# A change to a kernel

A Trainium2 kernel in raw Bass. Each change is traced through the code before it is run; then its result is given, and at the end why.

## The inputs

From the reference program:

~~~python
D_MODEL = 1024
BATCH = 1
SEQ = 256
DEPTH = 1
D_MIX = D_MODEL
HEAD_DIM = 64
D_RWKV = D_MIX // 2
D_NSA = D_MIX - D_RWKV
RWKV_HEADS = D_RWKV // HEAD_DIM
NSA_Q_HEADS = D_NSA // HEAD_DIM
NSA_KV_HEADS = 2
NSA_GROUP = NSA_Q_HEADS // NSA_KV_HEADS
D_KV = NSA_KV_HEADS * HEAD_DIM
LORA_W = 64
LORA_A = 64
LORA_G = 128
RWKV_SIZES = (D_RWKV, D_RWKV, D_RWKV, LORA_W, LORA_A, LORA_G)
N_RWKV_COLS = sum(RWKV_SIZES)
CMP_BLOCK = 32
CMP_STRIDE = 16
CMP_HIDDEN = 256
SEL_BLOCK = 64
SEL_TOPK = 16
WINDOW = 512
Q_BLOCK = 128
NSA_SIZES = (D_NSA, D_KV, D_KV, D_KV, D_KV, D_KV, D_KV, 3 * NSA_Q_HEADS)
N_NSA_COLS = sum(NSA_SIZES)
N_IN = N_RWKV_COLS + N_NSA_COLS
D_FF = -(-8 * D_MODEL // (3 * 256)) * 256
NORM_EPS = 1e-6
GN_EPS = 64e-5
NEG = -1e30
BIG = 1e30
DEPTH_2 = 2
EPS = 1e-6
BLOCK_Q = 128
D_FF_2 = 2816
GLA_HEADS = 4
GLA_DK = 64
GLA_DV = 128
GLA_GATE_RANK = 16
GLA_GATE_NORMALIZER = 16.0
GLA_CHUNK = 64
FOX_HEADS = 8
FOX_DH = 64
DSA_HEADS = 16
DSA_DH = 64
def setup_inputs(seed=0):
    out = dict(first_inputs(seed))
    for name, value in second_inputs(seed + 1).items():
        if name != "x":
            out[name + "_2"] = value
    return out
def setup_inputs(seed=0):
    import zlib
    import numpy as np
    out = dict(_drawn_inputs(seed))
    spreads = {}
    factors = {'rwkv_k_k': 2.725,
     'rwkv_lnx_w': 2.933,
     'rwkv_lnx_b': 4.095,
     'nsa_pe_k': 5.528,
     'gla_b_gate_2': 5.475,
     'gla_norm_g_2': 3.893,
     'mla_kv_norm_g_2': 8.0,
     'final_norm_g_2': 2.73}
    for name, (base, spread) in spreads.items():
        noise = np.random.default_rng([zlib.crc32(name.encode()), seed]).standard_normal(out[name].shape)
        drawn = base * np.exp(spread * noise) if base else spread * noise
        out[name] = __import__('jax').numpy.asarray(drawn.astype(out[name].dtype))
    for name, factor in factors.items():
        out[name] = (out[name] * factor).astype(out[name].dtype)
    return out
~~~

## The kernel

This version passes the check below. Parts that the changes do not touch are left out, as marked.

~~~python
from contextlib import ExitStack
import numpy as np
import concourse.bass as bass
from concourse import mybir
F32 = mybir.dt.float32
F32R = mybir.dt.float32r
U8 = mybir.dt.uint8
ALU = mybir.AluOpType
ACT = mybir.ActivationFunctionType
AX = mybir.AxisListType
P = 128
T, D = 256, 1024
TT, KC = T // P, D // P
F = 2816
FC = F // P
HD = 64
# ... lines 17 to 26 left out
NSLOTS = 0
# ... lines 28 to 43 left out
IN_ITEMS = ([("col", 0), ("col", 1)] + [("col", b) for b in range(2, 6)] + [("zw", j) for j in range(4)]
            + [("za", j) for j in range(4)] + [("g", j) for j in range(4)] + [("col", b) for b in range(6, 22)]
            + [("tok", 0), ("tok", 1), ("gate", 0)])
# ... lines 47 to 58 stand in the diff
        def sb(name, shape, dt=F32):
            at[name] = nc.sbuf_base
            return ctx.enter_context(nc.sbuf_tensor(name, shape, dt))
        def over(name, shape, under, skip=0):
# ... lines 63 to 69 stand in the diff
                 "ynT_ps ynT_ev cmp_z cmp_h cmp_hact cmp_kv cmp_ready gates_ready gates_ps gate_tok "
# ... lines 71 to 84 left out
        small = sb("small", [P, 256])
        WK = 20480
        wk = sb("wk", [P, WK])
        ps = [ctx.enter_context(nc.psum_tensor(f"ps{i}", [P, 512], F32)) for i in range(8)]
# ... lines 89 to 99 left out
        ident = C("ident")
# ... lines 101 to 105 left out
        ss, rstd = small[:, 0:2], small[:, 2:4]
# ... lines 107 to 144 left out
        def att_units(kind):
            units = []
            for t in range(TT):
                K, tk = P * (t + 1), slice(t * P, (t + 1) * P)
# ... lines 149 to 177 left out
        gz, gab, gmn, gcs = W(6400, 2, T), W(6912, 2, T), W(7424, 2, T), W(7936, 2, T)
# ... lines 179 to 192 left out
        qiT = W(8192, 4, T)
        kiT = W(12288, 2, T)
        idxs = W(9472, 2, T)
        wtok = small[:, 208:224].rearrange("p (t h) -> p t h", t=2)
        selm = W(13568, 2, T)
        ckv = W(14080, 2, 256)
# ... lines 199 to 201 left out
        csc = W(9984, T)
        UN = {k: att_units(k) for k in ("nsa", "fox", "dsa")}
        UB = {"nsa": 0, "fox": len(UN["nsa"]), "dsa": len(UN["nsa"]) + len(UN["fox"])}
        IB, n = {}, 0
# ... lines 206 to 208 left out
        TN = {n: i for i, n in enumerate([0, 1, 3, 4, 5, 6, 7, 8])}
        MIX_OF = {0: 0, 4: 1, 7: 2}
        FFN_OF = {1: 0, 3: 1, 5: 2, 6: 3, 8: 4}
# ... lines 212 to 223 stand in the diff
                    sp.wait_ge(s[f"free{j}"], r + 1)
                    sp.dma_start(ring[:, j, :],
                                 wstream[bass.ds(r * RING + (RING + j), 1)].rearrange("a p n -> p (a n)")
                                 ).then_inc(s[f"land{j}"], 16)
# ... lines 228 to 236 stand in the diff
        def _(pe):
            def land(i):
                pe.wait_ge(s[f"land{i % RING}"], 16 * (i // RING + 1))
            def mm(o, l, r, start=True, stop=True):
                return pe.matmul(o, l, r, start=start, stop=stop, skip_group_check=True)
            def norm_T(n):
                k = TN[n]
                for t in range(TT):
                    pe.wait_ge(s["xn_ready"], 2 * n + t + 1)
# ... lines 246 to 250 left out
                if n in FFN_OF:
                    pe.wait_ge(s["uT_lo"], 4 * (FFN_OF[n] + 1))
# ... lines 253 to 256 left out
            def gate_up(j):
# ... lines 258 to 263 left out
                last.then_inc(s["gu_ps"], 1)
            def down(j, start, stop):
                for t in range(TT):
                    for half in range(2):
                        for n, (a, b) in enumerate(PASSES):
# ... lines 269 to 274 stand in the diff
                def step(c, r=0):
                    pe.wait_ge(s["lo_a"], r + (q + c + 1))
                    if q + c >= 2:
                        pe.wait_ge(s["h_ready"], r + (q + c - 1))
                    gate_up(c)
                    if c:
                        pe.wait_ge(s["lo_b"], r + (q + c))
                        pe.wait_ge(s["h_ready"], r + (q + c))
# ... lines 283 to 290 left out
                pe.wait_ge(s["lo_b"], q + FC)
                pe.wait_ge(s["h_ready"], q + FC)
                down(FC - 1, False, True)
            def out_proj(o, b):
                pe.wait_ge(s["mix_ready"], o + 1)
                for i in range(3):
                    land(b + i)
                    for c in range(3 * i, min(3 * i + 3, KC)):
                        w = slot(b + i)[:, (c % 3) * D:(c % 3 + 1) * D]
                        for t in range(TT):
# ... lines 301 to 306 stand in the diff
            def item(q):
                if q >= 4:
                    pe.wait_ge(s["item_ev"], q - 3)
                return ps[4 + q % 4]
            def col_block(bank, b, blk):
                i = b + blk // 3
                if blk % 3 == 0:
                    land(i)
                w = slot(i).rearrange("p (k f) -> p k f", k=KC)
                for k in range(KC):
                    last = mm(bank[:, 0:T], w[:, k, (blk % 3) * P:(blk % 3 + 1) * P], uT[:, k, :], k == 0, k == KC - 1)
                return last
            def tok_block(bank, i, t, lo, hi):
                w = slot(i).rearrange("p (k f) -> p k f", k=KC)
                for k in range(KC):
                    last = mm(bank[:, 0:hi - lo], uT[:, k, t * P:(t + 1) * P], w[:, k, lo:hi], k == 0, k == KC - 1)
                return last
            def freed(n, i):
                pe.wait_ge(s["item_ps"], n)
                pe.sem_inc(s[f"free{i % RING}"], 1)
# ... lines 327 to 486 left out
            def attention(kind, go, value, beside={}):
                units, b = UN[kind], UB[kind]
                n = len(units)
                if kind == "dsa":
                    pe.wait_ge(s["t5_in"], 16)
                pe.wait_ge(s[go], value)
                for i in range(n + 3):
                    if i in beside:
                        beside[i]()
                    if i < n:
                        u, a = b + i, units[i]
                        if u >= 3:
                            pe.wait_ge(s["max_ready"], u - 2)
                        o = ps[u % 3][:, 0:a["K"]]
                        if "head" in a:
                            h = a["head"]
                            mm(o, ident[0:8, h:h + 1].to_broadcast([8, P]), fneg[0:8, 0:a["K"]], True, False)
                            mm(o, fsum[0:8, a["tk"]], ident[0:8, h:h + 1].to_broadcast([8, a["K"]]), False, False)
                        if "t5" in a:
                            mm(o, C("reverse"), a["t5"], True, False)
                        mm(o, a["q"], a["k"], kind == "nsa", True).then_inc(s["S_ps"], 1)
                    if 2 <= i < n + 2:
                        u, a = b + i - 2, units[i - 2]
                        pe.wait_ge(s["p_ready"], u + 1)
                        if u >= 2:
                            pe.wait_ge(s["pT_ev"], u - 1)
                        for k in range(0, a["K"], P):
                            w = min(P, a["K"] - k)
                            last = pe.transpose(ps[3 + u % 2][0:w, k:k + P], Pp[:, u % 3, k:k + w], ident)
                        last.then_inc(s["pT_ps"], 1)
                    if i >= 3:
                        u, a = b + i - 3, units[i - 3]
                        pe.wait_ge(s["pT_ev"], u + 1)
                        if u % 8 == 0 and u >= 16:
                            pe.wait_ge(s["o_ready"], u // 8 - 1)
                        for k in range(0, a["K"], P):
                            w = min(P, a["K"] - k)
                            last = mm(ps[5 + u // 8 % 2][:, u % 8 * HD:(u % 8 + 1) * HD], PT[0:w, u % 2, k:k + P], a["v"][k // P],
                                      k == 0, k + P >= a["K"])
                        last.then_inc(s["o_ps"], 1)
            def even_in():
                b = BASE["even_in"]
                for n, it in enumerate(EVEN_ITEMS):
# ... lines 530 to 537 left out
                    elif it[0] == "gz":
                        if it[1] == 0:
                            pe.wait_ge(s["item_ev"], IB["even"] + 1)
# ... lines 541 to 543 left out
                    else:
# ... lines 545 to 547 left out
                        last = tok_block(bank, b + 5 + w, t, 0 if w else P, 3 * P)
                    last.then_inc(s["item_ps"], 1)
                    if (it[0] == "col" and it[1] % 3 == 2) or (it[0] == "tok" and it[1] == 1):
                        freed(q + 1, b + 5 + it[2] if it[0] == "tok" else b + it[1] // 3)
            def gla():
                pe.wait_ge(s["gla_k"], 1)
                for c in range(2):
                    last = pe.transpose(ps[2][:, c * P:(c + 1) * P], gkd[:, c, 0:P], ident)
                last.then_inc(s["tok_ps"], 1)
                for t in range(TT):
# ... lines 558 to 581 left out
            def odd_in():
                b = BASE["odd_in"]
# ... lines 584 to 607 stand in the diff
                    q = IB["ukv"] + n
# ... lines 609 to 615 left out
                    else:
                        _, t, half = it
# ... lines 618 to 620 left out
                        for c in range(2):
                            last = mm(bank[:, :], cT[:, c, t * P:(t + 1) * P], w[:, c, half * 512:(half + 1) * 512],
                                      c == 0, c == 1)
# ... lines 624 to 635 stand in the diff
                    for half in range(2):
                        for c in range(4):
                            last = pe.transpose(ps[4 * t * 0 + 2 * t + half][:, c * P:(c + 1) * P],
                                                odsa[:, t, (4 * half + c) * P:(4 * half + c + 1) * P], ident)
                        last.then_inc(s["oT_ps"], 1)
            pe.wait_ge(s["first_loaded"], 16)
# ... lines 642 to 668 stand in the diff
                for c in range(4):
# ... lines 670 to 684 stand in the diff
        def _(act):
            cnt = {}
            ready = dict.fromkeys(names, 0)
            def A(ins, name="a_step", n=1):
                cnt[name] = cnt.get(name, 0) + n
                ins.then_inc(s[name], n)
                act.wait_ge(s[name], cnt[name])
            def gain(n):
                if n >= 2:
# ... lines 694 to 704 stand in the diff
                if n in MIX_OF:
# ... lines 706 to 710 left out
                if n in FFN_OF:
                    f, k = FFN_OF[n], TN[n]
                    hi_a(f, 0)
                    for i in range(4):
                        act.wait_ge(s["xT_ps"], 4 * k + i + 1)
                        c0, t = 4 * (i % 2), i // 2
                        act.copy(uT_r[0][:, c0:c0 + 4, t * P:(t + 1) * P],
                                 ps[4 + i][:, :].rearrange("p (c n) -> p c n", c=4)).then_inc(s["uT_hi"], 1)
            def hi_a(f, c, r=0, rr=0):
# ... lines 720 to 724 left out
            def hi_b(f, c, r=0):
# ... lines 726 to 840 left out
            def attention(kind):
                units, b = UN[kind], UB[kind]
                n = len(units)
                for i in range(n + 2):
                    if i < n:
                        u, a = b + i, units[i]
                        act.wait_ge(s["max_ready"], u + 1)
                        if u >= 3:
                            act.wait_ge(s["pT_ps"], u - 2)
                        if u % 8 == 0 and u >= 16:
                            act.wait_ge(s["o_ready"], u // 8 - 1)
                        act.activation(Pp[:, u % 3, 0:a["K"]], SS[:, u % 3, 0:a["K"]], ACT.Exp, scale=-1.0,
                                       bias=nmax[:, u % 4:u % 4 + 1],
                                       accum_out=den[:, u % 16:u % 16 + 1]).then_inc(s["p_ready"], 1)
                    if i >= 2:
                        u, a = b + i - 2, units[i - 2]
                        act.wait_ge(s["pT_ps"], u + 1)
                        if u >= 2:
                            act.wait_ge(s["o_ps"], u - 1)
                        w = min(P, a["K"])
                        nn = P * -(-a["K"] // P)
                        act.copy(PT[0:w, u % 2, 0:nn], ps[3 + u % 2][0:w, 0:nn]).then_inc(s["pT_ev"], 1)
            def even_in():
                for n, it in enumerate(EVEN_ITEMS):
# ... lines 865 to 876 left out
                    elif it[0] == "col":
# ... lines 878 to 886 left out
                        else:
                            if j == 12:
                                act.wait_ge(s["pads_ready"], 4)
                            for g in range(2):
                                r = slice(g * HD, (g + 1) * HD)
                                A(act.copy(fkT[r, j - 12, g, :], bank[r, :]), "item_ev" if g else "a_step")
                    else:
# ... lines 894 to 905 stand in the diff
                        tk = slice(t * P, (t + 1) * P)
                        i = 2 * c + t
                        act.activation(gE1[:, c, tk], gcs[:, c, tk], ACT.Exp, scale=1 / 16.0,
                                       bias=small[:, 64 + i:65 + i]).then_inc(s["e_ready"], 1)
                        act.activation(gE2[:, c, tk], gcs[:, c, tk], ACT.Exp, scale=-1 / 16.0,
                                       bias=small[:, 72 + i:73 + i]).then_inc(s["e_ready"], 1)
                act.activation(small[:, 80:82], small[:, 84:86], ACT.Exp, scale=1 / 16.0).then_inc(s["e_ready"], 1)
# ... lines 913 to 918 left out
            def odd_in():
                for n, it in enumerate(ODD_ITEMS):
                    q = IB["odd"] + n
                    act.wait_ge(s["item_ps"], q + 1)
# ... lines 923 to 947 stand in the diff
                    bk = ps[4 + q % 4]
                    if it[0] == "kh":
                        for g in range(2):
                            r = slice(g * HD, (g + 1) * HD)
# ... lines 952 to 963 stand in the diff
            act.dma_start(W(5120, MASKS), masks_in).then_inc(s["masks_loaded"], 16)
            gain(1)
# ... lines 966 to 995 stand in the diff
        @block.gpsimd
        def _(gp):
            cnt = {}
            def G(ins, name="g_step"):
                cnt[name] = cnt.get(name, 0) + 1
                ins.then_inc(s[name], 1)
                gp.wait_ge(s[name], cnt[name])
            def rsqrt(o, i, scale, eps, name):
                n = i.shape[1]
# ... lines 1005 to 1012 stand in the diff
            gp.wait_ge(s["first_loaded"], 16)
# ... lines 1014 to 1019 stand in the diff
            gp.wait_ge(s["item_ps"], IB["in"] + len(IN_ITEMS))
            G(gp.memset(AA4[3], 0.0))
            gp.wait_ge(s["ab_ready"], 1)
            for k in range(3):
                G(gp.memset(AA4[k], 0.0), "id_ready")
# ... lines 1025 to 1033 stand in the diff
            G(gp.memset(gA, 0.0), "id_ready")
            G(gp.memset(gS, 0.0), "id_ready")
# ... lines 1036 to 1043 stand in the diff
            gp.wait_ge(s["xT_ps"], 4 * TN[7] + 4)
# ... lines 1045 to 1050 stand in the diff
        def _(v):
            cnt = {}
            def V(ins, name="v_step"):
                cnt[name] = cnt.get(name, 0) + 1
                ins.then_inc(s[name], 1)
# ... lines 1056 to 1065 stand in the diff
                        v.wait_ge(s["xT_ps"], 4 * k + 2 * t + 2)
                        V(v.tensor_copy(uT[:, 4:8, t * P:(t + 1) * P],
                                        ps[5 + 2 * t][:, :].rearrange("p (c n) -> p c n", c=4)), "uT_v")
                if n in FFN_OF:
                    f = FFN_OF[n]
                    lo_a(f, 0)
                    for i in range(4):
                        v.wait_ge(s["uT_hi"], 4 * f + i + 1)
                        c0, t = 4 * (i % 2), i // 2
                        v.tensor_tensor(uT_r[1][:, c0:c0 + 4, t * P:(t + 1) * P],
                                        ps[4 + i][:, :].rearrange("p (c n) -> p c n", c=4),
                                        uT_r[0][:, c0:c0 + 4, t * P:(t + 1) * P].bitcast(F32),
                                        ALU.subtract).then_inc(s["uT_lo"], 1)
            def lo_a(f, c, r=0):
                q, i = FC * f, BASE[f"ffn{f}"] + c
                v.wait_ge(s["hi_a"], r + (q + c + 1))
                v.tensor_tensor(w_gu[:, c % 2, 1, :], slot(i)[:, 0:2 * D], w_gu[:, c % 2, 0, :].bitcast(F32),
                                ALU.subtract).then_inc(s["lo_a"], 1)
            def lo_b(f, c, r=0):
                q, i = FC * f, BASE[f"ffn{f}"] + c
                v.wait_ge(s["hi_b"], r + (q + c + 1))
                v.tensor_tensor(w_dn[:, c % 2, 1, :], slot(i)[:, 2 * D:3 * D], w_dn[:, c % 2, 0, :].bitcast(F32),
# ... lines 1088 to 1099 stand in the diff
                    n = q + c
                    v.wait_ge(s["silu_ready"], r + (n + 1))
                    h, hr = sg[:, c % 2, :], h_r[:, c % 2, :, :]
                    v.tensor_tensor(h, h, ps[4 + c % 2][:, T:2 * T], ALU.mult).then_inc(s["h_mul"], 1)
                    v.wait_ge(s["h_mul"], r + (n + 1))
                    if n >= 2:
                        v.wait_ge(s["down_done"], r + (n - 1))
                    v.tensor_copy(hr[:, 0, :], h).then_inc(s["h_hi"], 1)
                    v.wait_ge(s["h_hi"], r + (n + 1))
                    v.tensor_tensor(hr[:, 1, :], h, hr[:, 0, :].bitcast(F32), ALU.subtract).then_inc(s["h_ready"], 1)
# ... lines 1110 to 1117 left out
                with v.Fori(0, 4 * LOOPS, 4) as r:
                    for j in range(4):
# ... lines 1120 to 1127 stand in the diff
                dst = [lora[:, 0, :], lora[:, 1, :]] + [m[:, j, :] for m in (pk, pr, pv) for j in range(4)]
                def shift(js):
                    for j in js:
                        v.wait_ge(s["item_ev"], IB["in"] + order[j] + 1)
# ... lines 1132 to 1134 left out
                        v.sem_inc(s["raw_free"], 1)
# ... lines 1136 to 1138 left out
                v.wait_ge(s["masks_ready"], 1)
# ... lines 1140 to 1237 left out
            def attention(kind, beside={}):
                units, b = UN[kind], UB[kind]
                n = len(units)
                def result(grp):
                    v.wait_ge(s["o_ps"], 8 * (grp + 1))
                    V(v.reciprocal(rden, den[:, grp % 2 * 8:grp % 2 * 8 + 8]))
                    g = grp - b // 8
                    o = ps[5 + grp % 2][:, :].rearrange("p (h n) -> p h n", h=8)
                    if kind == "nsa":
                        t, br = g // 3, g % 3
                        V(v.tensor_tensor(rden, rden, gtok[:, t, br:24:3], ALU.mult))
                        dst = onsa[:, t, :]
                    elif kind == "fox":
                        br, dst = 0, ofox[:, g, :]
                    else:
                        br, dst = 0, odsa[:, g // 2, g % 2 * 512:(g % 2 + 1) * 512]
                    dst = dst.rearrange("p (h n) -> p h n", h=8)
                    r = rden.unsqueeze(2).to_broadcast([P, 8, HD])
                    if br:
                        V(v.tensor_tensor(obr, o, r, ALU.mult))
                        V(v.tensor_tensor(dst, dst, obr, ALU.add), "o_ready")
                    else:
                        V(v.tensor_tensor(dst, o, r, ALU.mult), "o_ready")
                for i in range(n):
                    if i in beside:
                        beside[i]()
                    u, a = b + i, units[i]
                    K = a["K"]
                    v.wait_ge(s["S_ps"], u + 1)
                    if u >= 3:
                        v.wait_ge(s["p_ready"], u - 2)
                    V(v.tensor_tensor_reduce(SS[:, u % 3, 0:K], ps[u % 3][:, 0:K], a["dist"], -a["scale"], 3e38,
                                             ALU.add, ALU.min, nmax[:, u % 4:u % 4 + 1]), "max_ready")
                    if i % 8 == 4 and i > 8:
                        result(u // 8 - 1)
                result((b + n) // 8 - 1)
            def mix_T(n0, c0):
                for t in range(TT):
                    v.wait_ge(s["oT_ps"], n0 + t + 1)
                    V(v.tensor_copy(yT[:, c0:c0 + 4, t * P:(t + 1) * P],
# ... lines 1278 to 1284 stand in the diff
                V(v.tensor_tensor(gmn, gmn, gab, ALU.subtract))
# ... lines 1286 to 1337 left out
            def odd_in():
# ... lines 1339 to 1342 left out
                for t in range(TT):
                    K = P * (t + 1)
                    for h in range(8):
                        n = 8 * t + h
                        v.wait_ge(s["idx_relu"], n + 1)
                        rl, sc = idxs[:, n % 2, 0:K], score[:, 0:K]
                        if h:
                            V(v.scalar_tensor_tensor(sc, rl, wtok[:, t, h:h + 1], sc, ALU.mult, ALU.add), "idx_acc")
                        else:
                            V(v.tensor_scalar(sc, rl, wtok[:, t, h:h + 1], None, ALU.mult), "idx_acc")
                    causal = C("causal", P * (1 - t), P * (1 - t) + K)
                    V(v.tensor_tensor(sc, sc, causal, ALU.add))
                    for r in range(TOPK // 8):
                        V(v.max(small[:, 152:160], sc))
                        V(v.match_replace(sc, small[:, 152:160], sc, -3e38))
                    V(v.tensor_scalar(sc, sc, -2e38, NEG, ALU.is_gt, ALU.mult))
# ... lines 1359 to 1389 stand in the diff
                    v.wait_ge(s["oT_ps"], 4 + 2 * t + half + 1)
# ... lines 1391 to 1398 stand in the diff
def column_blocks(w, cols, width=3 * P):
    cols = np.concatenate([cols, np.full((-len(cols)) % width, -1)])
# ... lines 1401 to 1408 left out
    return list(np.concatenate([g, u, down.reshape(FC, P, D)], axis=2))
# ... lines 1410 to 1415 left out
def lay_out(i):
# ... lines 1417 to 1434 left out
    e_cols = np.concatenate([r(0, 512), 1024 + r(512), 1552 + r(1024), 512 + r(512), 2576 + r(512)])
# ... lines 1436 to 1442 stand in the diff
    slots += [padded(uk), padded(uv)]
    slots += row_blocks(i["odd_w_out_2"][0])
    slots += ffn2(1, 1)
    wstream = np.stack(slots)
    assert wstream.shape == (NSLOTS, P, SLOT)
    gains = [i["norm1_g"][0], i["norm2_g"][0], i["norm_f_g"]] + [i["norm_g_2"][a, b] for a in range(2) for b in range(3)]
    gains = np.concatenate(gains + [i["final_norm_g_2"]])
    gains = np.ascontiguousarray(np.broadcast_to(gains, (P, gains.size)))
# ... lines 1451 to 1490 left out
def kernel(**inputs):
# ... lines 1492 to 1496 left out
    scratch = nc.dram_tensor("t5_row", (16, 384), F32, kind="Internal").ap()
# ... lines 1498 to 1501 left out
~~~

## The check

Each version is built for the chip and then run in the instruction-level simulator with its race detector on. The run must end, and the outputs must be finite and agree with the reference within bounds. A version can fail by a data race, a semaphore race, a deadlock, NaN or inf, wrong values, a read of memory that it has not written, or a refusal by the build. The simulator fills memory that was never written with NaN and refuses most reads of bytes that still belong to an earlier tile.

## Change 1, to the kernel above

~~~diff
--- before.py
+++ after.py
@@ -47,12 +47,13 @@
 EVEN_ITEMS = ([("small", 0)] + [("col", b) for b in range(4)] + [("gz", 0), ("gz", 1)]
               + [("col", b) for b in range(4, 16)]
               + [("tok", t, n) for n in range(3) for t in range(TT)])
-ODD_ITEMS = ([("col", b) for b in range(13)] + [("ckv", t) for t in range(TT)] + [("small", t) for t in range(TT)])
+ODD_ITEMS = ([("ki", 0)] + [("ckv", t) for t in range(TT)] + [("small", t) for t in range(TT)]
+             + [("qi", j) for j in range(4)] + [("q", j) for j in range(8)])
 UKV_ITEMS = [("kh", j) for j in range(8)] + [("vh", t, n) for t in range(TT) for n in range(2)]
 FIRST = COL["reverse"][0]
 RWKV_UNITS = 16
 QUADS = RWKV_UNITS // 4
-def build(nc, x_in, wstream, gains, consts_in, masks_in, scratch, out):
+def build(nc, x_in, wstream, gains, consts_in, masks_in, scratch, out, upto=99):
     ctx = ExitStack()
     with ctx:
         at = {}
@@ -63,7 +64,7 @@
             return nc.alloc_sbuf_tensor_at(name, shape, F32R, offset=at[under] + 4 * skip)
         names = ("x_loaded first_loaded consts_loaded masks_loaded masks_ready gain0 gain1 land0 land1 land2 land3 free0 free1 free2 free3 "
                  "a_step v_step g_step ss_ready rstd_ready xn_ready x_done xT_ps uT_a uT_v "
-                 "gu_ps silu_ready h_mul h_hi h_ready gu_done down_done hi_a hi_b lo_a lo_b uT_hi uT_lo mix_ready op_acc item_ps item_ev "
+                 "acc0_done gu_ps silu_ready h_mul h_hi h_ready gu_done down_done hi_a hi_b lo_a lo_b uT_hi uT_lo mix_ready op_acc item_ps item_ev "
                  "shift_ready lora_in raw_free kk_sq n2_ps kk_clamped kk_sqrt kk_n2_read rk_ready bon_ps "
                  "bonus_read pads_ready eye_ready csm_ready e_ready scan_in ab_ready tok_ps tok_ev id_ready A_ps A_read "
                  "P_ps P_ev dM_ps M_ready rhs_ps rhs_ev sa_ps sa_ev y_ps s_ps y_ev s_ev var_ready grs_ready yn_ready "
@@ -212,12 +213,13 @@
         LOOPS = (FC - 6) // 4
         @block.sync
         def _(sp):
-            sp.dma_start(x[:], x_in.rearrange("(t p) d -> p t d", p=P)).then_inc(s["x_loaded"], 16)
+            for t in range(TT):
+                sp.dma_start(x[:, t, :], x_in[t * P:(t + 1) * P, :]).then_inc(s["x_loaded"], 16)
             for i in range(RING):
                 if i == 1:
                     sp.wait_ge(s["consts_loaded"], 16)
                 sp.dma_start(ring[:, i, :], wstream[i]).then_inc(s[f"land{i}"], 16)
-            NS = NSLOTS
+            NS = {0: 8, 1: 8, 2: 11, 3: 14, 4: 36, 5: 58, 6: 66, 7: 69, 8: 113, 9: 120, 10: 123}.get(upto, NSLOTS)
             rounds = (NS - RING) // RING
             with sp.Fori(0, rounds) as r:
                 for j in range(RING):
@@ -228,9 +230,20 @@
             for i in range(RING * (rounds + 1), NS):
                 sp.wait_ge(s[f"free{i % RING}"], i // RING)
                 sp.dma_start(ring[:, i % RING, :], wstream[i]).then_inc(s[f"land{i % RING}"], 16)
-            sp.wait_ge(s["xn_ready"], 2 * 10)
-            sp.dma_start(out.rearrange("(t p) d -> p t d", p=P), x[:]).then_inc(s["stored"], 16)
-            sp.wait_ge(s["stored"], 16)
+            if upto < 12:
+                L = {0: 0, 1: 0, 2: 0, 3: 0, 4: 2, 5: 3, 6: 4, 7: 4, 8: 6, 9: 7, 10: 7, 11: 9}[upto]
+                g = 2 if L == 0 else min(L, 8) + 2
+                sp.wait_ge(s["masks_loaded"], 16)
+                xd = {3: 1, 4: 3, 5: 4, 6: 4, 7: 5, 8: 7, 9: 7, 10: 7, 11: 8}.get(upto, 0)
+                if xd: sp.wait_ge(s["x_done"], 2 * xd)
+                sp.wait_ge(s["gain0"], 16 * ((g + 1) // 2))
+                sp.wait_ge(s["gain1"], 16 * (g // 2))
+                if upto >= 6: sp.wait_ge(s["t5_out"], 16)
+                if upto >= 9: sp.wait_ge(s["t5_in"], 16)
+            for t in range(TT):
+                sp.wait_ge(s["xn_ready"], 2 * 9 + t + 1 if upto >= 12 else 1)
+                sp.dma_start(out[t * P:(t + 1) * P, :], x[:, t, :]).then_inc(s["stored"], 16)
+            sp.wait_ge(s["stored"], 16 * TT)
         def slot(i):
             return ring[:, i % RING, :]
         @block.tensor
@@ -269,6 +282,8 @@
                             last = mm(ps[2 * t + half][:, :], h_r[:, j % 2, a, t * P:(t + 1) * P],
                                       w_dn[:, j % 2, b, half * 512:(half + 1) * 512],
                                       start and n == 0, stop and n == 2)
+                    if stop and t == 0:
+                        last.then_inc(s["acc0_done"], 1)
                 last.then_inc(s["down_done"], 1)
             def ffn(f):
                 q = FC * f
@@ -301,6 +316,8 @@
                             for half in range(2):
                                 last = mm(ps[2 * t + half][:, :], yT[:, c, t * P:(t + 1) * P],
                                           w[:, half * 512:(half + 1) * 512], c == 0, c == KC - 1)
+                            if c == KC - 1 and t == 0:
+                                last.then_inc(s["op_acc"], 1)
                     last.then_inc(s[f"free{(b + i) % RING}"], 1)
                 pe.wait_ge(s[f"free{(b + 2) % RING}"], (b + 2) // RING + 1)
                 pe.sem_inc(s["op_acc"], 1)
@@ -584,24 +601,39 @@
                 for n, it in enumerate(ODD_ITEMS):
                     q = IB["odd"] + n
                     bank = item(q)
-                    if it[0] == "col":
-                        last = col_block(bank, b, it[1])
+                    if it[0] == "ki":
+                        last = col_block(bank, b, 0)
+                    elif it[0] in ("qi", "q"):
+                        blk = it[1] + (4 if it[0] == "q" else 0)
+                        last = col_block(bank, b + 1, blk)
                     elif it[0] == "ckv":
-                        last = tok_block(bank, b + 4, it[1], P, 3 * P)
+                        last = tok_block(bank, b, it[1], P, 3 * P)
                     else:
                         w = C("odd_small").rearrange("p (k n) -> p k n", k=KC)
                         for k in range(KC):
                             last = mm(bank[:, 0:8], uT[:, k, it[1] * P:(it[1] + 1) * P], w[:, k, :],
                                       k == 0, k == KC - 1)
                     last.then_inc(s["item_ps"], 1)
-                    if (it[0] == "col" and it[1] % 3 == 2) or it == ("ckv", 1):
-                        freed(q + 1, b + 4 if it[0] == "ckv" else b + it[1] // 3)
-                pe.wait_ge(s["c_n"], 1)
-                for c in range(2):
-                    for t in range(TT):
-                        last = pe.transpose(ps[3][:, c * T + t * P:c * T + (t + 1) * P],
-                                            ckv[:, t, c * P:(c + 1) * P], ident)
-                last.then_inc(s["c_ps"], 1)
+                    if it == ("ckv", 1):
+                        freed(q + 1, b)
+                    if it[0] in ("qi", "q") and blk % 3 == 2:
+                        freed(q + 1, b + 1 + blk // 3)
+                    if it == ("qi", 3):
+                        pe.wait_ge(s["c_n"], 1)
+                        for c in range(2):
+                            for t in range(TT):
+                                last = pe.transpose(ps[3][:, c * T + t * P:c * T + (t + 1) * P],
+                                                    ckv[:, t, c * P:(c + 1) * P], ident)
+                        last.then_inc(s["c_ps"], 1)
+                    if it[0] == "q":
+                        for m in (2 * it[1], 2 * it[1] + 1):
+                            t, h = m // 8, m % 8
+                            if m >= 2:
+                                pe.wait_ge(s["idx_relu"], m - 1)
+                            if m == 0:
+                                pe.wait_ge(s["item_ev"], q)
+                            mm(ps[m % 2][:, 0:P * (t + 1)], qiT[:, h // 2, t * P:(t + 1) * P],
+                               kiT[:, h % 2, 0:P * (t + 1)]).then_inc(s["idx_ps"], 1)
                 pe.wait_ge(s["c_ev"], 1)
                 b = BASE["uk_uv"]
                 for n, it in enumerate(UKV_ITEMS):
@@ -624,12 +656,6 @@
                     last.then_inc(s["item_ps"], 1)
                     if it == ("kh", 7) or it == ("vh", 1, 1):
                         freed(q + 1, b if it[0] == "kh" else b + 1)
-                for n in range(16):
-                    t, h = n // 8, n % 8
-                    if n >= 2:
-                        pe.wait_ge(s["idx_relu"], n - 1)
-                    mm(ps[n % 2][:, 0:P * (t + 1)], qiT[:, h // 2, t * P:(t + 1) * P],
-                       kiT[:, h % 2, 0:P * (t + 1)]).then_inc(s["idx_ps"], 1)
             def odd_oT():
                 for t in range(TT):
                     pe.wait_ge(s["o_ready"], UB["dsa"] // 8 + 2 * (t + 1))
@@ -642,27 +668,34 @@
             norm_T(0)
             pe.wait_ge(s["consts_loaded"], 16)
             w_in()
+            if upto < 1: return
             compress()
             rwkv_tok()
             compress_out()
             rwkv()
+            if upto < 2: return
             attention("nsa", "cmp_ready", 2, {6: lambda: rwkv_T(0), 18: lambda: rwkv_T(1)})
+            if upto < 3: return
             for t in range(TT):
                 pe.wait_ge(s["o_ready"], 3 * (t + 1))
                 for c in range(4):
                     last = pe.transpose(ps[2 + t][:, c * P:(c + 1) * P], onsa[:, t, c * P:(c + 1) * P], ident)
                 last.then_inc(s["oT_ps"], 1)
             out_proj(0, BASE["w_out"])
+            if upto < 4: return
             norm_T(1)
             ffn(0)
+            if upto < 5: return
             norm_T(3)
             ffn(1)
+            if upto < 6: return
             norm_T(4)
             mm(ps[7][0:16, 0:384], C("t5")[0:32, :], C("t5_onehot")[0:32, :]).then_inc(s["t5_ps"], 1)
             pe.wait_ge(s["t5_sb"], 1)
             even_in()
             gla()
             tok_T(ogla, 2)
+            if upto < 7: return
             attention("fox", "gla_ready", 2)
             for t in range(TT):
                 pe.wait_ge(s["o_ready"], UB["fox"] // 8 + t + 1)
@@ -670,15 +703,19 @@
                     last = pe.transpose(ps[2 + t][:, c * P:(c + 1) * P], ofox[:, t, c * P:(c + 1) * P], ident)
                 last.then_inc(s["oT_ps"], 1)
             out_proj(1, BASE["even_out"])
+            if upto < 8: return
             norm_T(5)
             ffn(2)
             norm_T(6)
             ffn(3)
+            if upto < 9: return
             norm_T(7)
             odd_in()
-            attention("dsa", "idx_relu", 16)
+            if upto < 10: return
+            attention("dsa", "item_ev", IB["ukv"] + len(UKV_ITEMS))
             odd_oT()
             out_proj(2, BASE["odd_out"])
+            if upto < 11: return
             norm_T(8)
             ffn(4)
         @block.scalar
@@ -694,11 +731,11 @@
                     act.wait_ge(s["xn_ready"], 2 * (n - 1))
                 act.dma_start(gb[:, n % 2, :], gains[:, n * D:(n + 1) * D]).then_inc(s[f"gain{n % 2}"], 16)
             def norm(n):
-                if n:
-                    act.wait_ge(s["x_done"], n)
-                else:
-                    act.wait_ge(s["x_loaded"], 16)
-                for t in range(TT):
+                for t in range(TT):
+                    if n:
+                        act.wait_ge(s["x_done"], 2 * (n - 1) + t + 1)
+                    else:
+                        act.wait_ge(s["x_loaded"], 16 * (t + 1))
                     A(act.activation(xn[:, t, :], x[:, t, :], ACT.Square, accum_out=ss[:, t:t + 1]), "ss_ready")
                 if 1 <= n <= 8:
                     gain(n + 1)
@@ -894,12 +931,18 @@
                         _, t, w = it
                         lo, nn = (0, 256) if w == 0 else (256 + 384 * (w - 1), 384)
                         A(act.copy(evtok[:, t, lo:lo + nn], bk[:, 0:nn]), "item_ev")
+                    if it == ("gz", 1):
+                        log_gates()
+                    if it == ("col", 11):
+                        gla_decays()
+            def log_gates():
                 A(act.activation(gab, gz, ACT.Abs))
                 A(act.activation(fab[0:8, :], fz[0:8, :], ACT.Abs))
                 A(act.activation(gab, gab, ACT.Exp, scale=-1.0))
                 A(act.activation(fab[0:8, :], fab[0:8, :], ACT.Exp, scale=-1.0))
                 A(act.activation(gab, gab, ACT.Ln, bias=1.0))
                 A(act.activation(fab[0:8, :], fab[0:8, :], ACT.Ln, bias=1.0), "gk_ab")
+            def gla_decays():
                 act.wait_ge(s["gk_cs"], 1)
                 for c in range(2):
                     for t in range(TT):
@@ -923,25 +966,31 @@
                     bk = ps[4 + q % 4]
                     bank = bk[:, 0:T]
                     j = it[1]
-                    if it[0] == "col" and j < 8:
+                    if it[0] == "q":
                         A(act.mul(oqT[:, j, :], bank, HD ** -0.5), "item_ev")
-                    elif it[0] == "col" and j < 12:
-                        A(act.mul(qiT[:, j - 8, :], bank, HD ** -0.5), "item_ev")
-                    elif it[0] == "col":
-                        act.wait_ge(s["pads_ready"], 7)
+                        for m in (2 * j, 2 * j + 1):
+                            K = P * (m // 8 + 1)
+                            act.wait_ge(s["idx_ps"], m + 1)
+                            if m >= 2:
+                                act.wait_ge(s["idx_acc"], m - 1)
+                            act.activation(idxs[:, m % 2, 0:K], ps[m % 2][:, 0:K], ACT.Relu).then_inc(s["idx_relu"], 1)
+                    elif it[0] == "qi":
+                        A(act.mul(qiT[:, j, :], bank, HD ** -0.5), "item_ev")
+                    elif it[0] == "ki":
+                        act.wait_ge(s["pads_ready"], 5)
                         for g in range(2):
                             r = slice(g * HD, (g + 1) * HD)
                             A(act.copy(kiT[r, g, :], bank[r, :]), "item_ev" if g else "a_step")
                     elif it[0] == "ckv":
                         A(act.copy(ckv[:, j, :], bank), "item_ev")
+                        A(act.activation(csc, ckv[:, j, :], ACT.Square, accum_out=small[:, 88 + j:89 + j]), "c_ss")
                     else:
                         A(act.mul(wtok[:, j, :], bk[:, 0:8], 8 ** -0.5), "item_ev")
-                for t in range(TT):
-                    A(act.activation(csc, ckv[:, t, :], ACT.Square, accum_out=small[:, 88 + t:89 + t]), "c_ss")
                 act.wait_ge(s["c_ps"], 1)
                 for c in range(2):
                     A(act.mul(cT[:, c, :], ps[3][:, c * T:(c + 1) * T], C("kv_norm", c, c + 1)),
                       "c_ev" if c else "a_step")
+                act.wait_ge(s["pads_ready"], 7)
                 for n, it in enumerate(UKV_ITEMS):
                     q = IB["ukv"] + n
                     act.wait_ge(s["item_ps"], q + 1)
@@ -952,12 +1001,6 @@
                             A(act.copy(khT[g][r, it[1], :], bk[r, 0:T]), "item_ev" if g else "a_step")
                     else:
                         A(act.copy(vh[:, it[1], it[2] * 512:(it[2] + 1) * 512], bk[:, :]), "item_ev")
-                for n in range(16):
-                    K = P * (n // 8 + 1)
-                    act.wait_ge(s["idx_ps"], n + 1)
-                    if n >= 2:
-                        act.wait_ge(s["idx_acc"], n - 1)
-                    act.activation(idxs[:, n % 2, 0:K], ps[n % 2][:, 0:K], ACT.Relu).then_inc(s["idx_relu"], 1)
             act.dma_start(cst[:, 0:FIRST], consts_in[:, 0:FIRST]).then_inc(s["first_loaded"], 16)
             gain(0)
             act.dma_start(cst[:, FIRST:NCONST], consts_in[:, FIRST:NCONST]).then_inc(s["consts_loaded"], 16)
@@ -966,30 +1009,40 @@
             act.wait_ge(s["first_loaded"], 16)
             norm(0)
             w_in()
+            if upto < 1: return
             compress()
             rwkv()
+            if upto < 2: return
             attention("nsa")
+            if upto < 4: return
             norm(1)
             ffn(0)
             norm(2)
+            if upto < 5: return
             norm(3)
             ffn(1)
+            if upto < 6: return
             norm(4)
             act.wait_ge(s["t5_ps"], 1)
             A(act.copy(ffb[0:16, 0:2, :].rearrange("p a b -> p (a b)")[:, 0:384], ps[7][0:16, 0:384]), "t5_sb")
             act.dma_start(scratch, ffb[0:16, 0:2, :].rearrange("p a b -> p (a b)")[:, 0:384]).then_inc(s["t5_out"], 16)
             even_in()
             gla()
+            if upto < 7: return
             attention("fox")
             act.wait_ge(s["t5_out"], 16)
+            if upto < 8: return
             norm(5)
             ffn(2)
             norm(6)
             ffn(3)
+            if upto < 9: return
             norm(7)
             act.dma_start(bias16, bass.AP(scratch.tensor, 0, [[1, P], [384, 16], [1, T]])).then_inc(s["t5_in"], 16)
             odd_in()
+            if upto < 10: return
             attention("dsa")
+            if upto < 11: return
             norm(8)
             ffn(4)
             norm(9)
@@ -1005,8 +1058,9 @@
                 G(gp.tensor_scalar(o, i, scale, eps, ALU.mult, ALU.add))
                 G(gp.tensor_tensor(o, o, C("neg_half", 0, n), ALU.pow), name)
             def norm(n):
-                gp.wait_ge(s["ss_ready"], 2 * (n + 1))
-                rsqrt(rstd, ss, 1.0 / D, 1e-6, "rstd_ready")
+                for t in range(TT):
+                    gp.wait_ge(s["ss_ready"], 2 * n + t + 1)
+                    rsqrt(rstd[:, t:t + 1], ss[:, t:t + 1], 1.0 / D, 1e-6, "rstd_ready")
             G(gp.memset(raw[:, :, 0:1], 0.0), "scan_in")
             G(gp.memset(zk[:, 2, :], 0.0), "scan_in")
             G(gp.memset(zv[:, 2, :], 0.0), "scan_in")
@@ -1014,6 +1068,7 @@
             norm(0)
             gp.wait_ge(s["masks_loaded"], 16)
             G(gp.tensor_copy(msk[:], W(5120, MASKS)), "masks_ready")
+            if upto < 1: return
             for k in (ksT, kwT, kcT[:]):
                 G(gp.memset(k, 0.0), "pads_ready")
             G(gp.memset(Sst, 0.0))
@@ -1025,9 +1080,12 @@
             for t in range(TT):
                 gp.wait_ge(s["var_ready"], t + 1)
                 rsqrt(small[:, 96 + 8 * t:104 + 8 * t], small[:, 112 + 8 * t:120 + 8 * t], 1.0 / HD, 64e-5, "grs_ready")
+            if upto < 4: return
             norm(1)
             norm(2)
+            if upto < 5: return
             norm(3)
+            if upto < 6: return
             norm(4)
             G(gp.memset(fkT, 0.0), "pads_ready")
             gp.wait_ge(s["gla_k"], 1)
@@ -1036,8 +1094,10 @@
             for t in range(TT):
                 gp.wait_ge(s["var_ready"], 2 + t + 1)
                 rsqrt(small[:, 128 + 4 * t:132 + 4 * t], small[:, 136 + 4 * t:140 + 4 * t], 1.0 / P, 1e-6, "grs_ready")
+            if upto < 8: return
             norm(5)
             norm(6)
+            if upto < 9: return
             norm(7)
             G(gp.memset(kiT, 0.0), "pads_ready")
             G(gp.memset(khT[0], 0.0), "pads_ready")
@@ -1045,6 +1105,8 @@
             G(gp.memset(khT[1], 0.0), "pads_ready")
             gp.wait_ge(s["c_ss"], 2)
             rsqrt(small[:, 90:92], small[:, 88:90], 1.0 / 256, 1e-6, "c_rs")
+            if upto < 10: return
+            if upto < 11: return
             norm(8)
             norm(9)
         @block.vector
@@ -1056,10 +1118,12 @@
                 v.wait_ge(s[name], cnt[name])
             def norm(n, dst=None):
                 v.wait_ge(s[f"gain{n % 2}"], 16 * (n // 2 + 1))
-                v.wait_ge(s["rstd_ready"], n + 1)
-                for t in range(TT):
+                for t in range(TT):
+                    v.wait_ge(s["rstd_ready"], 2 * n + t + 1)
                     V(v.scalar_tensor_tensor((xn if dst is None else dst)[:, t, :], x[:, t, :], rstd[:, t:t + 1],
                                              gb[:, n % 2, :], ALU.mult, ALU.mult), "xn_ready")
+                    if n == 2:
+                        v.sem_inc(s["x_done"], 1)
                 if n in MIX_OF:
                     k = TN[n]
                     for t in range(TT):
@@ -1088,12 +1152,13 @@
                                 ALU.subtract).then_inc(s["lo_b"], 1)
                 v.wait_ge(s["lo_b"], r + (q + c + 1))
                 v.sem_inc(s[f"free{i % RING}"], 1)
-            def residual(scale):
-                for t in range(TT):
+            def residual(scale, first, n, last, m):
+                for t, (sem, k) in enumerate(((first, n), (last, m))):
+                    v.wait_ge(s[sem], k)
                     for half in range(2):
                         xs = x[:, t, half * 512:(half + 1) * 512]
                         V(v.scalar_tensor_tensor(xs, ps[2 * t + half][:, :], scale, xs, ALU.mult, ALU.add),
-                          "x_done" if (t, half) == (1, 1) else "v_step")
+                          "x_done" if half else "v_step")
             def ffn(f, scale):
                 q = FC * f
                 def step(c, r=0):
@@ -1120,8 +1185,7 @@
                         step(2 + j, r)
                 for c in range(2 + 4 * LOOPS, FC):
                     step(c)
-                v.wait_ge(s["down_done"], q + FC)
-                residual(scale)
+                residual(scale, "acc0_done", f + 1, "down_done", q + FC)
             def w_in():
                 v.wait_ge(s["scan_in"], 3)
                 order = {j: n for n, it in enumerate(IN_ITEMS) if it[0] == "col" for j in [it[1]]}
@@ -1278,7 +1342,7 @@
                                     ps[2 + t][:, :].rearrange("p (c n) -> p c n", c=4)),
                       "mix_ready" if t else "v_step")
             def even_in():
-                v.wait_ge(s["item_ev"], IB["even"] + len(EVEN_ITEMS))
+                v.wait_ge(s["item_ev"], IB["even"] + EVEN_ITEMS.index(("gz", 1)) + 1)
                 V(v.tensor_scalar(gmn, gz, 0.0, None, ALU.min))
                 V(v.tensor_scalar(fmn[0:8, :], fz[0:8, :], 0.0, None, ALU.min))
                 v.wait_ge(s["gk_ab"], 1)
@@ -1359,31 +1423,38 @@
                     V(v.tensor_tensor(selm[:, t, 0:K], sc, causal, ALU.add), "sel_ready")
             norm(0)
             w_in()
+            if upto < 1: return
             rwkv()
+            if upto < 2: return
             compress()
             attention("nsa", {8: lambda: rwkv_out(0), 20: lambda: rwkv_out(1)})
+            if upto < 3: return
             mix_T(0, 4)
-            v.wait_ge(s["op_acc"], 1)
-            residual(1.0)
+            residual(1.0, "op_acc", 1, "op_acc", 2)
+            if upto < 4: return
             norm(1)
             ffn(0, 1.0)
             norm(2, x)
-            V(v.tensor_copy(small[:, 24:25], small[:, 0:1]), "x_done")
+            if upto < 5: return
             norm(3)
             ffn(1, 0.5)
+            if upto < 6: return
             norm(4)
             even_in()
             gla()
+            if upto < 7: return
             attention("fox")
             mix_T(2, 4)
-            v.wait_ge(s["op_acc"], 2)
-            residual(1.0)
+            residual(1.0, "op_acc", 3, "op_acc", 4)
+            if upto < 8: return
             norm(5)
             ffn(2, 0.5)
             norm(6)
             ffn(3, 0.5)
+            if upto < 9: return
             norm(7)
             odd_in()
+            if upto < 10: return
             attention("dsa")
             for t in range(TT):
                 for half in range(2):
@@ -1391,8 +1462,8 @@
                     V(v.tensor_copy(yT[:, 4 * half:4 * half + 4, t * P:(t + 1) * P],
                                     ps[2 * t + half][:, :].rearrange("p (c n) -> p c n", c=4)),
                       "mix_ready" if (t, half) == (1, 1) else "v_step")
-            v.wait_ge(s["op_acc"], 3)
-            residual(1.0)
+            residual(1.0, "op_acc", 5, "op_acc", 6)
+            if upto < 11: return
             norm(8)
             ffn(4, 0.5)
             norm(9, x)
@@ -1436,7 +1507,7 @@
     slots += column_blocks(ev, e_cols)
     slots += row_blocks(i["even_w_out_2"][0])
     slots += ffn2(0, 1) + ffn2(1, 0)
-    o_cols = np.concatenate([r(1024), 1280 + r(512), 1792 + r(64), 1792 + r(64), 1024 + r(256)])
+    o_cols = np.concatenate([1792 + r(64), 1792 + r(64), 1024 + r(256), 1280 + r(512), r(1024)])
     slots += column_blocks(od, o_cols)
     uk = i["mla_w_uk_2"][0].transpose(2, 0, 1).reshape(2, P, D).transpose(1, 0, 2).reshape(P, 2 * D)
     uv = i["mla_w_uv_2"][0].transpose(1, 0, 2).reshape(2, P, D).transpose(1, 0, 2).reshape(P, 2 * D)
~~~

### Trace

1. The hunks in order.
   - Item lists: `ODD_ITEMS` becomes ki, ckv, small, qi, q; `build` gains `upto=99`.
   - `names`: adds `acc0_done`.
   - Sync: x is loaded by two DMAs, both on `x_loaded`; `NS` comes from a dict that defaults to `NSLOTS`; out is stored by two DMAs on `stored`.
   - PE `down` and `out_proj`: an early increment after the t=0 banks (ps0, ps1).
   - PE `odd_in`: new block numbers, c transposes after qi 3, index matmuls into ps0/ps1 beside the q items.
   - Early returns for `upto`, all dead at 99.
   - ACT `norm`: per-t waits on `x_done` or `x_loaded`.
   - ACT `even_in`: `log_gates` and `gla_decays` move inside the item loop.
   - ACT `odd_in`: Relu, squares and `pads_ready` waits move.
   - Pool `norm`: one rsqrt per column, `rstd_ready` twice per norm.
   - DVE: per-t `norm`, `sem_inc` of `x_done` for n=2, `residual` with two waits, an earlier start of `even_in`, a shorter `attention` tail dependency.
   - `o_cols` is reordered.

2. Load of x. The writer issues, for t=0 and t=1, `sp.dma_start(x[:, t, :], ...).then_inc(s["x_loaded"], 16)`, with no wait between them. The reader is ACT `norm(0)`: `act.wait_ge(s["x_loaded"], 16 * (t + 1))`. At t=0 this is `x_loaded >= 16`, followed by a Square of `x[:, 0, :]`. Which increments can bring the count to 16? DMA 0 alone gives 16. DMA 1 alone also gives 16, and so does a mixture, such as 10 of DMA 0 and 6 of DMA 1. The Trainium skill's DMA page says that each DMA engine posts its own +1, that completion is not FIFO per issuing engine, and that two in-flight DMAs sharing one semaphore let an early wait pass before the first has landed. It recommends one semaphore per in-flight slot.

3. Could something else order DMA 0 before that Square? Before `norm(0)` ACT also waits `first_loaded >= 16`, which belongs to its own constants DMA and says nothing about x. SP's next wait, `consts_loaded`, comes after both x DMAs are issued. Nothing holds back DMA 1 until DMA 0 completes. The old code had one DMA and one wait of 16, which only that DMA could meet. The new wait at 16 can be met by different increments. The wait of 32 at t=1 needs both DMAs and is sound, but it comes after the t=0 read.

4. Store. Both stores add 16 to `stored`, and the only wait is `16 * TT` = 32, which needs both. `xn_ready` is waited at 2*9+1=19 and 20; norm 9 writes x t=0 as increment 19 and t=1 as 20. This closes.

5. `x_done` counts. Each residual gives 2 and norm 2 gives 2: mix 0 gives 1-2, ffn 0 3-4, norm 2 5-6, ffn 1 7-8, mix 1 9-10, ffn 2 11-12, ffn 3 13-14, mix 2 15-16, ffn 4 17-18. ACT waits `2 * (n - 1) + t + 1`: norm 1 waits 1 and 2, norm 5 waits 9 and 10, norm 9 waits 17 and 18. These agree.

6. DVE's own count. `V(..., "x_done")` raises `cnt`, but `v.sem_inc(s["x_done"], 1)` in norm 2 does not. From ffn 1 on, the self-wait is two too low: it asks 5 where the increment makes 7, so it passes at once. Does DVE then read x unordered? Its next read of x[:, 0] is in norm 4, after `rstd_ready` 9. That follows `ss_ready` 9, which follows ACT's wait of `x_done >= 7`, the real increment of that write. For t=1 the chain goes through 8. Within the residual the four slices are disjoint. No data hazard is found here; the self-wait has only lost its purpose.

7. Per-t norm. Pool waits `ss_ready` 2n+t+1 and signals `rstd_ready` twice per norm; DVE waits 2n+t+1. Rewriting `rstd[:, 0:1]` for norm 3 follows ACT's `x_done >= 5`, raised after DVE finished norm 2's t=0 product (V waits on `xn_ready` before the `sem_inc`). The operands become [P,1] SBUF slices with `C("neg_half", 0, 1)`. This closes.

8. `residual` early start. In `down(FC - 1, False, True)` the t=0 banks finish with `acc0_done` and t=1 then writes ps2 and ps3. DVE reads ps0 and ps1 meanwhile, which are different banks. The TensorE page has matmuls complete in program order, so the t=0 increment covers both halves. `acc0_done` is f+1 for each ffn, once each. `op_acc` gets 1 from the c=7, t=0 matmul and 2 from the `sem_inc`, which waits on `free` raised by the last matmul; mixes then use 1/2, 3/4, 5/6. The new banks and counts agree.

9. Odd blocks. The new columns are 128+256 = 384, then 512+1024 = 1536 = 12 blocks, so 1+4 = 5 slots as before. ki uses block 0 of slot b and ckv columns P to 3P of it; qi uses blocks 0-3 and q blocks 4-11 from b+1. Slot b is freed after ckv 1, the others at `blk % 3 == 2`. The weights match the items.

10. Odd index interleave. q0 is item 9. At m=0 PE waits `item_ev >= IB+9`, covering ki and all qi. PE issues m=0 and 1 without a Relu wait beyond that; ACT evacuates q0, then waits `idx_ps` 1 and 2. At j=1, m=2 asks `idx_relu >= 1`, given after q0; m=3 asks 2. At j=7, m=15 asks `idx_relu` 14, raised at j=6. ACT's Relu m asks `idx_acc` m-1 from DVE, whose `wtok` input was evacuated earlier on ACT. No cycle appears. c_n precedes this: ckv squares raise `c_ss` to 2, Pool answers, PE transposes into ps3, which no item bank uses (items take ps4-ps7).

11. Pads. kiT is the fifth `pads_ready` increment and the khT pair the sixth and seventh; ACT waits 5 before ki and 7 before ukv. The Relu buffers idxs (words 9472-9983) do not meet csc (9984 on) or qiT (8192-9215). This closes.

12. `even_in`. DVE now starts at the end of ("gz", 1), when gz and fz are evacuated. `gla_decays` waits `gk_cs` after ("col", 11); DVE needs only gz and fz plus `gk_ab` on the printed lines. The later reads in `gla`, and any reuse of the gab region, are in lines left out, so they stay undecided.

13. Weighing. The most certain fault lies at the start of the kernel: `x_loaded >= 16` can be met by either of two unordered DMAs, so the wait does not name the data it protects. That is first a semaphore race, and the possible stale read of `x[:, 0, :]` (a data race) follows from it. The too-low self-wait of step 6 is harmless on the printed lines, and step 12 is only possible. The forecast is a refusal by the race detector on `x_loaded`; a pass would need the detector to treat same-queue DMAs as completing in order.

Verdict before the run: it fails with a semaphore race (chance of passing: 13 in 100).

### Result

The version failed with a semaphore race.

~~~text
SemaphoreRace: Activation (I-5978) waits for semaphore $100 x_loaded >= 16, which can be met by SP (I-57) (incremented it to 16) and also by SP (I-58) (incremented it to 32): on hardware the wait may pass after either.
~~~

## Trying a fix

Steps 2 and 3 found it: I-57 and I-58 are the two x DMAs, both adding to `x_loaded`, and I-5978 is ACT's wait for 16 at t=0. Each half needs its own semaphore; making SP wait between the DMAs would undo their overlap.

~~~diff
--- before.py
+++ after.py
@@ -63,5 +63,5 @@
         def over(name, shape, under, skip=0):
             return nc.alloc_sbuf_tensor_at(name, shape, F32R, offset=at[under] + 4 * skip)
-        names = ("x_loaded first_loaded consts_loaded masks_loaded masks_ready gain0 gain1 land0 land1 land2 land3 free0 free1 free2 free3 "
+        names = ("x_loaded x_loaded1 first_loaded consts_loaded masks_loaded masks_ready gain0 gain1 land0 land1 land2 land3 free0 free1 free2 free3 "
                  "a_step v_step g_step ss_ready rstd_ready xn_ready x_done xT_ps uT_a uT_v "
                  "acc0_done gu_ps silu_ready h_mul h_hi h_ready gu_done down_done hi_a hi_b lo_a lo_b uT_hi uT_lo mix_ready op_acc item_ps item_ev "
@@ -215,5 +215,5 @@
         def _(sp):
             for t in range(TT):
-                sp.dma_start(x[:, t, :], x_in[t * P:(t + 1) * P, :]).then_inc(s["x_loaded"], 16)
+                sp.dma_start(x[:, t, :], x_in[t * P:(t + 1) * P, :]).then_inc(s[("x_loaded", "x_loaded1")[t]], 16)
             for i in range(RING):
                 if i == 1:
@@ -736,5 +736,5 @@
                         act.wait_ge(s["x_done"], 2 * (n - 1) + t + 1)
                     else:
-                        act.wait_ge(s["x_loaded"], 16 * (t + 1))
+                        act.wait_ge(s[("x_loaded", "x_loaded1")[t]], 16)
                     A(act.activation(xn[:, t, :], x[:, t, :], ACT.Square, accum_out=ss[:, t:t + 1]), "ss_ready")
                 if 1 <= n <= 8:
~~~

Each wait of 16 can now be met only by the DMA that fills the half read next, so the reported race closes. `stored` needs no such split, since its one wait counts both DMAs. One more semaphore is allocated, probably within the limit. The main risk is a second fault that this race hid, above all in `even_in` and `gla`, where DVE no longer waits for all items and left-out lines decide. A pass is somewhat likelier than not. Chance of passing: 64 in 100.

The patched version failed with a data race.

~~~text
PsumBankConflict: PSUM bank conflict (core 0): PE WRITE(ps4) and the earlier Activation READ(ps4) both use PSUM bank 4, partitions 0-31, and nothing orders them: the earlier instruction is Activation instruction #436 and engine PE is only synchronized with Activation instructions through #433. Two engines may not access one 2048-byte PSUM bank within the same 32-partition quadrant at the same time, reads included and whether or not their bytes overlap (here partitions 0-127 on Activation and 0-127 on PE): the bank is one single-ported RAM per partition and the hardware does not arbitrate. On trn2 the NEFF runs to completion and NRT reports TRAINIUM_NC_ERROR_TYPE_PSUM_COLLISION (NRT_EXEC_COMPLETED_WITH_ERR, code 1004), a colliding read can return corrupted data and a colliding Activation or DVE write is mostly dropped; measured for every pairing of a PE write, an Activation read or write and a DVE read or write in one block, clean across quadrants and across banks. Order the two with a semaphore wait, or put them on different banks. (neuron-cc's scheduler fences such pairs, in a pass 
~~~

### A second try, on top of the first

The `x_loaded` race is gone; another fault that it hid shows. The message is cut at its end. With `IB["even"]` likely 37, even item 23, ("tok", 0, 2), uses ps4. PE's item 24 waits for the evacuation of item 20 and for none later. The items after 20 cost ACT one copy each, so #433 and #436 match items 20 and 23, and the PE write likely stands in left-out lines of `gla`. Formerly DVE waited for all of `EVEN_ITEMS` before it could raise `gla_k`. The change shortened that wait to ("gz", 1), and `gla_decays` now precedes the tok copies. PE must wait for every evacuation itself. Restoring DVE's wait would deadlock, since ACT waits for `gk_cs` after ("col", 11).

~~~diff
--- before.py
+++ after.py
@@ -568,4 +568,5 @@
                         freed(q + 1, b + 5 + it[2] if it[0] == "tok" else b + it[1] // 3)
             def gla():
+                pe.wait_ge(s["item_ev"], IB["even"] + len(EVEN_ITEMS))
                 pe.wait_ge(s["gla_k"], 1)
                 for c in range(2):
~~~

PE enters `gla` only after ACT has read all item banks and written all of `evtok`, so ps4 is ordered. No cycle appears: PE has issued every even item by then, and ACT's remaining waits, `gk_cs` and `pads_ready`, do not need PE's `gla` on the printed lines. The risk is left-out DVE code that reads an ACT result before any PE result, or a fault in the reordered `odd_in`. The exact match of the numbers favours a pass. Chance of passing: 70 in 100.

The patched version passed the check.

The run confirms both cures together, in the simulator and not on a chip: each half of x has its own semaphore, and PE's `gla` follows every even evacuation. The early start of `even_in` on DVE stays; PE's start of `gla` before the last tok copies is given up. That the ps4 write stands in `gla`, and that DVE raises `gla_k` only after its wait in `even_in`, were guesses at left-out lines. So was "would deadlock", which was not run and needs left-out lines that raise `gk_cs`.

## Why change 1 failed

Two rules decide. A wait on a partial count names no DMA when two in flight add to one semaphore; the message says so, and the Trainium skill's DMA page agrees. Before the change one DMA carried all of x, so only it could meet 16. A chip is exposed too: that page records stale partitions with a shared semaphore, so the Square of `x[:, 0, :]` could read old bytes (not run).

By the second message, two engines may not use one PSUM bank in the same quadrant at once, reads included. As inferred from left-out lines, DVE's wait for all of `EVEN_ITEMS` had kept PE out of the banks indirectly, through `gla_k`.

The trace in hindsight. The forecast before the change's run was right, by the real cause. Step 2 decided it; step 3 correctly found no other order on the load.

One step is false. Step 1 lists, for DVE, "a shorter `attention` tail dependency"; DVE's `attention` is not changed. What changes is PE's gate, from `attention("dsa", "idx_relu", 16)` to `attention("dsa", "item_ev", IB["ukv"] + len(UKV_ITEMS))`, and no later step examines it.

Step 12 looked at the right hunk and left it undecided, but asked only about later reads in `gla` and the gab region; the bank that ACT was still reading was not asked about. Step 13 called this only possible, and the first try's run showed a fault there. The lower self-wait of step 6, 5 against 7, also stands in the patched version, so the checker accepts it.

To carry over. When one DMA is split into several in flight, check that each partial wait has its own semaphore, unless the transfer it does not count is ordered after the wait or after the transfers it counts: on a shared one without such an order, a count below the full total can be met before the wanted transfer has landed. When a wait is shortened, look also for the engines that it ordered indirectly.
